# A change to a kernel

A Trainium2 kernel in raw Bass. Each change is traced through the code before it is run; then its result is given, and at the end why.

## The inputs

From the reference program:

~~~python
D_MODEL = 1024
BATCH = 1
SEQ = 512
DEPTH = 1
DEC_BATCH = 8
DEC_SEQ = 1
PAST_LEN = 2048
PAGE_SIZE = 128
EPS = 1e-6
POOL_WINDOWS = (2, 4, 8, 16)
N_POOL_GROUPS = len(POOL_WINDOWS)
D_POOL = D_MODEL
POOL_GROUP = D_POOL // N_POOL_GROUPS
POOL_HIST = max(POOL_WINDOWS) - 1
ATT_GROUPS = ((128, 1), (512, 4), (2048, 16))
N_ATT_GROUPS = len(ATT_GROUPS)
N_SLOTS = 8
HEAD_DIM = 64
N_HEADS = N_ATT_GROUPS * N_SLOTS
D_ATT = N_HEADS * HEAD_DIM
D_ATT_OUT = N_SLOTS * HEAD_DIM
D_FF = 2816
CONV_W = 3
D_IN = D_POOL + 3 * D_ATT + 2 * D_MODEL
IN_SPLITS = (D_POOL, D_POOL + D_ATT, D_POOL + 2 * D_ATT, D_POOL + 3 * D_ATT, D_POOL + 3 * D_ATT + D_MODEL)
kernel_name = 'hybrid_pool_dilated_attn_convffn_step'
_drawn_inputs = setup_inputs
def setup_inputs(seed: int = 0) -> dict:
    key = jax.random.key(seed)
    ks = jax.random.split(key, 28)
    f32 = jnp.float32
    def nrm(k, shape, s=1.0):
        return jax.random.normal(k, shape, f32) * s
    def gain(k):
        return 1.0 + nrm(k, (DEPTH, D_MODEL), 0.05)
    L = [min(win, PAST_LEN) for win, _ in ATT_GROUPS]
    return {
        'x_prompt': nrm(ks[0], (BATCH, SEQ, D_MODEL)),
        'x_sample': nrm(ks[1], (DEC_BATCH, DEC_SEQ, D_MODEL)),
        'c_prompt': nrm(ks[2], (BATCH, D_MODEL)),
        'c_sample': nrm(ks[3], (DEC_BATCH, D_MODEL)),
        'cache_k_w128': nrm(ks[4], (DEPTH, DEC_BATCH, L[0], N_SLOTS, HEAD_DIM)),
        'cache_v_w128': nrm(ks[5], (DEPTH, DEC_BATCH, L[0], N_SLOTS, HEAD_DIM)),
        'cache_k_w512': nrm(ks[6], (DEPTH, DEC_BATCH, L[1], N_SLOTS, HEAD_DIM)),
        'cache_v_w512': nrm(ks[7], (DEPTH, DEC_BATCH, L[1], N_SLOTS, HEAD_DIM)),
        'cache_k_w2048': nrm(ks[8], (DEPTH, DEC_BATCH, L[2], N_SLOTS, HEAD_DIM)),
        'cache_v_w2048': nrm(ks[9], (DEPTH, DEC_BATCH, L[2], N_SLOTS, HEAD_DIM)),
        'state_pool': nrm(ks[10], (DEPTH, DEC_BATCH, POOL_HIST, D_POOL)),
        'state_conv': nrm(ks[11], (DEPTH, DEC_BATCH, CONV_W - 1, 2 * D_FF)),
        'w_ada': nrm(ks[12], (DEPTH, D_MODEL, 6 * D_MODEL), 0.5 * D_MODEL ** -0.5),
        'b_ada': nrm(ks[13], (DEPTH, 6 * D_MODEL), 0.01),
        'g_pre_mix': gain(ks[14]),
        'g_post_mix': gain(ks[15]),
        'g_pre_ffn': gain(ks[16]),
        'g_post_ffn': gain(ks[17]),
        'w_in': nrm(ks[18], (DEPTH, D_MODEL, D_IN), D_MODEL ** -0.5),
        'w_pool_map': nrm(ks[19], (DEPTH, N_POOL_GROUPS, POOL_GROUP, POOL_GROUP), POOL_GROUP ** -0.5),
        'pool_scale': 1.0 + nrm(ks[20], (DEPTH, D_POOL), 0.1),
        'w_proj_pool': nrm(ks[21], (DEPTH, D_POOL, D_MODEL), D_POOL ** -0.5),
        'w_proj_att': nrm(ks[22], (DEPTH, D_ATT_OUT, D_MODEL), D_ATT_OUT ** -0.5),
        'w_out': nrm(ks[23], (DEPTH, D_MODEL, D_MODEL), D_MODEL ** -0.5),
        'w_up': nrm(ks[24], (DEPTH, D_MODEL, 2 * D_FF), D_MODEL ** -0.5),
        'w_conv': nrm(ks[25], (DEPTH, CONV_W, 2 * D_FF), CONV_W ** -0.5),
        'b_conv': nrm(ks[26], (DEPTH, 2 * D_FF), 0.01),
        'w_down': nrm(ks[27], (DEPTH, D_FF, D_MODEL), D_FF ** -0.5),
    }
def setup_inputs(seed=0):
    import zlib
    import numpy as np
    out = dict(_drawn_inputs(seed))
    spreads = {}
    factors = {'b_ada': 3.604, 'g_post_mix': 4.027, 'g_post_ffn': 4.133, 'b_conv': 8.0}
    for name, (base, spread) in spreads.items():
        noise = np.random.default_rng([zlib.crc32(name.encode()), seed]).standard_normal(out[name].shape)
        drawn = base * np.exp(spread * noise) if base else spread * noise
        out[name] = jnp.asarray(drawn.astype(out[name].dtype))
    for name, factor in factors.items():
        out[name] = (out[name] * factor).astype(out[name].dtype)
    return out
~~~

## The kernel

This version passes the check below. Parts that the changes do not touch are left out, as marked.

~~~python
from contextlib import ExitStack
import concourse.bass as bass
from concourse import mybir
F32 = mybir.dt.float32
F32R = mybir.dt.float32r
BF16 = mybir.dt.bfloat16
ALU = mybir.AluOpType
ACT = mybir.ActivationFunctionType
AX_X = mybir.AxisListType.X
P = 128
D = 1024
KT = D // P
TP = 512
NB = 8
TC = TP + NB
HALF = TC // 2
NS, HD = 8, 64
DA = NS * HD
DILS = (1, 4, 16)
NG = len(DILS)
# ... lines 21 to 25 left out
FT = FF // P
EPS = 1e-6
NEG = -1e30
BIG = 3e38
NADA = 6 * KT
MC = NB + 1
# ... lines 32 to 48 left out
SADA = 8
# ... lines 50 to 67 left out
def program(nc, ins, outs):
# ... lines 69 to 72 left out
    with ExitStack() as ctx:
        def sem(name):
            return ctx.enter_context(nc.semaphore(name))
# ... lines 76 to 78 left out
        def region(nbytes):
            at = top[0]
# ... lines 81 to 83 left out
        def put(name, shape, dt, at):
            return nc.alloc_sbuf_tensor_at(name, [P, *shape], dt, offset=at)
        def new(name, shape, dt=F32):
            n = 2 if dt == BF16 else 4
            for s in shape:
                n *= s
            return put(name, shape, dt, region(n))
        FULL = KT * TC * 4
        r_act = region(2 * FULL)
        act_hi, act_lo = put("act_hi", [KT, TC], F32R, r_act), put("act_lo", [KT, TC], F32R, r_act + FULL)
        ffn = put("ffn", [KT, TC], F32, r_act)
        r_x = region(FULL)
        xT = put("xT", [KT, TC], F32, r_x)
# ... lines 97 to 101 left out
        x_rows = put("x_rows", [4, D], F32, r_z)
        xs_rows = put("xs_rows", [D], F32, r_z + FULL)
        c_rows, c_tanh, c_silu = (put(n, [D], F32, r_z + FULL + 4096 * i) for i, n in ((1, "c_rows"), (2, "c_tanh"), (3, "c_silu")))
        r_u = region(FULL)
        uT = put("uT", [KT, TC], F32, r_u)
# ... lines 107 to 114 left out
        ada_rows = new("ada_rows", [2, 2, P])
        r_ada = region(4 * UW * 4)
        vec_rows = put("vec_rows", [3, P], F32, r_ada)
# ... lines 118 to 127 left out
        def ada_slot(s):
            return ada_raw[s if s < SADA else 2 if s == SADA else 8 + s % 2 if s < OADA else 10 + s % 2]
        r_s = top[0]
        S = new("S", [2, 2, 256])
        PT = new("PT", [2, 512])
# ... lines 133 to 138 stand in the diff
        mod = new("mod", [NADA, MC])
        siluT = new("siluT", [KT * MC + 32 - MC])
        fold4 = new("fold4", [MC])
        sel = new("sel", [NG * NB], F32R)
        own_head, own_sample = new("own_head", [NS]), new("own_sample", [NB])
        vec = new("vec", [3 * 88])
        a_m, a_f, gg_m, gg_f = (new(n, [KT, MC]) for n in ("a_m", "a_f", "gg_m", "gg_f"))
        ident, ones = new("ident", [P]), new("ones", [1])
        smpT = new("smpT", [PAIRS, 9, NB])
        u_tail = new("u_tail", [KT, TAIL])
# ... lines 149 to 155 stand in the diff
        picked, stat_t = new("picked", [16, 4]), new("stat_t", [4, 2, 2])
        gap, wgt, share = new("gap", [2, 2, 4]), new("wgt", [2, 2, 4]), new("share", [2, 2, 4])
        total, rtotal = new("total", [2, 4]), new("rtotal", [2, 4])
        small = new("small", [KT, NB])
        seed = new("seed", [14])
# ... lines 161 to 189 left out
        hu_rows = put("hu_rows", [CONV_TAIL, P], F32, r_cv)
        y_rows = put("y_rows", [4, D], F32, r_ff)
        ys_rows = put("ys_rows", [D], F32, r_ff + 16384)
        acc = [psum("acc0", [P, 2, 512]), psum("acc1", [P, 2, 512])]
# ... lines 194 to 206 stand in the diff
            return x.rearrange("p (r a i) -> p a i r", r=NR, a=2)
        def in_time(x):
            return x.rearrange("p a (i r) -> p a i r", r=NR)
        def blk(x, i):
# ... lines 211 to 213 left out
        raw_full = [sem(f"raw_full{i}") for i in range(RAW)]
        ada_in = [sem(f"ada_in{i}") for i in range(8)]
        kS_full = [sem(f"kS_full{i}") for i in range(4)]
        vS_full = sem("vS_full")
        ada_done, ada_rowed, folded, ada_out = sem("ada_done"), sem("ada_rowed"), sem("folded"), sem("ada_out")
        q_split, q_cast, q_out, pr_zeroed, pv_done = sem("q_split"), sem("q_cast"), sem("q_out"), sem("pr_zeroed"), sem("pv_done")
        masks_ready, o_rowed = sem("masks_ready"), sem("o_rowed")
# ... lines 221 to 228 stand in the diff
            sem(x) for x in ("c_tanhed", "c_ready", "silu_turned", "silu_out", "vec_turned", "vec_out"))
        xs_loaded = sem("xs_loaded")
        x_turned, x_out, xs_turned, xs_out, hist_turned, hist_ready = (
            sem(x) for x in ("x_turned", "x_out", "xs_turned", "xs_out", "hist_turned", "hist_ready"))
        squared, summed, mean_ready, std_ready, rooted, rs_ready = (
            sem(x) for x in ("squared", "summed", "mean_ready", "std_ready", "rooted", "rs_ready"))
        xr_ready, gained, us_ready = sem("xr_ready"), sem("gained"), sem("us_ready")
        u_ready, act_ready, act_split, x_upd = sem("u_ready"), sem("act_ready"), sem("act_split"), sem("x_upd")
        v_turned, k_turned, v_nat, k_nat = sem("v_turned"), sem("k_turned"), sem("v_nat"), sem("k_nat")
        v_out, k_out = [sem(f"v_out{g}") for g in range(NG)], [sem(f"k_out{i}") for i in range(2)]
        stepped, maxed, expd, turned, copied, o_taken = (
            sem(x) for x in ("stepped", "maxed", "expd", "turned", "copied", "o_taken"))
        stat_moved, gap_ready, wgt_ready, share_ready, share_spread, o_joined, o_hid, o_lod = (
            sem(x) for x in ("stat_moved", "gap_ready", "wgt_ready", "share_ready", "share_spread", "o_joined", "o_hid", "o_lod"))
        smpT_ready, rows_turned, smp_ready, smp_stored, smp_back, new_rows = (
            sem(x) for x in ("smpT_ready", "rows_turned", "smp_ready", "smp_stored", "smp_back", "new_rows"))
        tail_turned, tail_ready, tail_stored = sem("tail_turned"), sem("tail_ready"), sem("tail_stored")
        pooled_split, mixed_hid, merged, merged_split = sem("pooled_split"), sem("mixed_hid"), sem("merged"), sem("merged_split")
        prod_done, score_sum, smp_in, smp_max, smp_exp = sem("prod_done"), sem("score_sum"), sem("smp_in"), sem("smp_max"), sem("smp_exp")
        o_new_ready, smp_turned, pr_ready, smp_summed, os_hid, os_lod = (
            sem(x) for x in ("o_new_ready", "smp_turned", "pr_ready", "smp_summed", "os_hid", "os_lod"))
        conv_used, conv_turned, ssqd = sem("conv_used"), sem("conv_turned"), sem("ssqd")
        tap1, taps, hu_tailed, gelud, gated, g_hid, g_lod = (
            sem(x) for x in ("tap1", "taps", "hu_tailed", "gelud", "gated", "g_hid", "g_lod"))
        hu_turned, hu_rowed, y_turned, ys_turned, y_ready, ys_ready, y_out = (
            sem(x) for x in ("hu_turned", "hu_rowed", "y_turned", "ys_turned", "y_ready", "ys_ready", "y_out"))
        silu_zeroed, copy_done, rows_done = sem("silu_zeroed"), sem("copy_done"), sem("rows_done")
# ... lines 256 to 263 left out
        def _(sp):
# ... lines 265 to 271 left out
            def ada_load(s):
                if s == SADA:
                    sp.wait_ge(ada_done, 3)
                if s == SADA + 1:
                    sp.wait_ge(ada_done, SADA)
                if s >= SADA + 2:
                    sp.wait_ge(ada_done, s - 1)
                sp.dma_start(ada_slot(s)[:, :, :], block_of(w_ada, ADA[s] * 2 * P, 2 * P)).then_inc(ada_in[s % 8], 16)
# ... lines 280 to 293 left out
                sp.dma_start(rows_of(p, g, 1), vN[:, g, :, :] if g else vN[:, 0, 3, :]).then_inc(v_out[g], 16)
            def store_k(p, g):
                i = p * NG + g
                sp.wait_ge(k_nat, i + 1)
# ... lines 298 to 304 stand in the diff
            for i, n in enumerate(("g_pre_mix", "g_post_mix", "g_pre_ffn", "g_post_ffn", "pool_scale")):
                sp.dma_start(vec_rows[48 + 8 * i:56 + 8 * i, 0, :], rows(ins[n])).then_inc(vec_loaded, 16)
            wc = rows(ins["w_conv"][0])
            sp.dma_start(vec_rows[0:88, 1, :], wc[0:88, :]).then_inc(vec_loaded, 16)
            sp.dma_start(vec_rows[0:44, 2, :], wc[88:132, :]).then_inc(vec_loaded, 16)
            sp.dma_start(vec_rows[44:88, 2, :], rows(ins["b_conv"])).then_inc(vec_loaded, 16)
            def pair_unit(n):
                _, p, k = UNITS[n]
                if k < 9:
                    g, part = divmod(k, 3)
                    at = p * P + (D + part * NG * DA + g * DA)
                elif k < 11:
                    at = p * 2 * P + (k - 9) * P
                else:
                    at = p * 2 * P + (D + 3 * NG * DA + (k - 11) // 2 * D + (k - 11) % 2 * P)
# ... lines 320 to 326 left out
            sp.dma_start(hist_rows[0:NB * POOL_HIST, :], ins["state_pool"][0].rearrange("b t n -> (b t) n")).then_inc(hist_loaded, 16)
# ... lines 328 to 440 left out
                    unit(("down", m, part), tiles(w_down)[:, r0:r1, m * P:(m + 1) * P])
# ... lines 442 to 463 left out
        def _(pool):
# ... lines 465 to 485 left out
            def sum_tiles(base, first):
                for k in range(KT):
                    pool.wait_ge(squared, first + k + 1)
                    if k == 0:
                        pool.tensor_copy(ssq[:, :], sq[:, 0, :]).then_inc(ssqd, 1)
# ... lines 491 to 497 stand in the diff
                evacuated(pool, ("pair", gi, 10))
                t0 = 2 * gi
                step(pool.tensor_copy(u_tail[:, t0:t0 + 2, :], uT[:, t0:t0 + 2, TP - POOL_HIST:TC]))
                for t in (t0, t0 + 1):
                    u = uT[:, t, 0:TP]
                    step(pool.tensor_copy(pw[:, 0, 16:17], uT[:, t, 0:1]))
# ... lines 504 to 522 left out
            for i in range(6):
                pool.wait_ge(kS_full[i % 4], 16 * (i // 4 + 1))
                pool.wait_ge(q_out, 4 * i + 4)
                pool.tensor_tensor(kS[i][:, :, :], kS[i][:, :, :], qB[i % 2][:, :, :], ALU.mult).then_inc(prod_done, 1)
            pool.wait_ge(prod_done, 6)
            pool.memset(prT[:, :, :], 0.0).then_inc(pr_zeroed, 1)
# ... lines 529 to 535 stand in the diff
                    evacuated(pool, ("up", i, half))
                    pool.tensor_copy(hu_tail[:, i + half * FT:i + half * FT + 1, :], he[half][i % 2][:, 2 + TP - 2:2 + TC].unsqueeze(1)).then_inc(hu_tailed, 1)
        @block.scalar
        def _(act):
            def split(n):
                if n >= len(UNITS):
                    return
                act.wait_ge(raw_full[n % RAW], 16 * (n // RAW + 1))
                if n >= HL:
                    act.wait_ge(unit_done, n - HL + 1)
                act.activation(w_hi[:, n % HL, 0:unit_cols(n)], raw[:, n % RAW, 0:unit_cols(n)], ACT.Copy).then_inc(hi_ready, 1)
            def free(s):
                return acc_free[SUM[s] % 2]
            def of(s):
                return accv[SUM[s] % 2]
            act.wait_ge(c_loaded, 32)
            act.activation(c_tanh[0:MC, :], c_rows[0:MC, :], ACT.Tanh, scale=0.5).then_inc(c_tanhed, 1)
# ... lines 553 to 570 stand in the diff
            def modulate(u, a, shift0, before, us, k):
                act.wait_ge(xr_ready, before + k + 1)
                act.activation(u[:, k, 0:TP], u[:, k, 0:TP], ACT.Identity, bias=mod[:, shift0 + k, PROMPT:MC], scale=a[:, k, PROMPT:MC]).then_inc(u_ready, 1)
                act.wait_ge(u_ready, before + k + 1)
# ... lines 575 to 583 stand in the diff
                modulate(uT, a_m, 0, 0, k // 2 + 1, k)
            def step(p, j):
                if 1 <= j <= STEPS:
                    t = p * STEPS + j - 1
                    act.wait_ge(turned, t + 1)
# ... lines 589 to 591 left out
                    act.activation(dst, src, ACT.Copy).then_inc(copied, 1)
# ... lines 593 to 601 left out
            def joined(p):
                act.wait_ge(o_joined, p + 1)
                act.activation(o_hi[:, p, 0:TP], oU[:, 0, :], ACT.Copy).then_inc(o_hid, 1)
# ... lines 605 to 653 left out
            for pos, (what, m) in enumerate(MID):
# ... lines 655 to 662 left out
                if what == "map":
                    for q in range(4):
# ... lines 665 to 669 left out
                        act.activation(halves(mix_hi[:, i, :]), of(("map", i)), ACT.Identity, scale=vec[:, 80 + i:81 + i]).then_inc(mixed_hid, 1)
# ... lines 671 to 676 left out
                def merged_hi(i):
                    act.wait_ge(merged, i + 1)
                    act.activation(act_hi[:, i, :], tha[:, i, :], ACT.Copy).then_inc(act_ready, 1)
# ... lines 680 to 685 left out
                if (what, m) == ("map", 1):
                    act.wait_ge(tail_turned, 1)
                    act.wait_ge(q_cast, 4)
                    act.activation(tail_rows[0:TAIL, :], psT[0:TAIL, :], ACT.Copy).then_inc(tail_ready, 1)
                if (what, m) == ("pp", 7):
                    act.wait_ge(smp_summed, 1)
                    act.activation(o_hi[:, :, TP:TC], psT[:, 0:PAIRS * NB].rearrange("p (a b) -> p a b", a=PAIRS), ACT.Copy).then_inc(os_hid, 1)
            for m in range(8):
                s = ("out", m)
                done(act, ("out", m, 0))
# ... lines 696 to 708 stand in the diff
                modulate(norm_u, a_f, 24, KT, 5, k)
            act.activation(seed[:, 13:14], eps[:, :], ACT.Gelu_apprx_tanh)
            for i in range(FT):
                m = i % 2
# ... lines 713 to 728 left out
                act.activation(g_hi[:, i, :], gm[m][:, :], ACT.Copy).then_inc(g_hid, 1)
            for m in range(8):
                for part in range(3):
                    done(act, ("down", m, part))
                    split(N["down", m, part] + 2)
# ... lines 734 to 740 stand in the diff
                        act.wait_ge(hu_turned, i + 1)
                        act.activation(hu_rows[0:2 * FT, 5 * i:5 * i + 5, :].rearrange("p a b -> p (a b)"), t[0:2 * FT, 0:5 * P], ACT.Copy).then_inc(hu_rowed, 1)
            root(4)
            for k in range(KT):
                act.wait_ge(y_turned, k + 1)
                act.activation(y_rows[:, :, k * P:(k + 1) * P], psT[:, 512 * (k % 2):512 * (k % 2) + 512].rearrange("p (a b) -> p a b", a=4),
                               ACT.Copy).then_inc(y_ready, 1)
            act.wait_ge(ys_turned, 1)
            act.activation(ys_rows[0:NB, :], acc[0][0:NB, :, :].rearrange("p a b -> p (a b)"), ACT.Copy).then_inc(ys_ready, 1)
        @block.vector
        def _(dve):
            n = [0]
            def mark(ins_):
                n[0] += 1
                ins_.then_inc(dve_step, 1)
                return n[0]
            def mine():
                dve.wait_ge(dve_step, n[0])
            def split(n):
                if n >= len(UNITS):
                    return
                dve.wait_ge(hi_ready, n + 1)
                cols = unit_cols(n)
                if n >= HL:
                    dve.wait_ge(unit_done, n - HL + 1)
                dve.tensor_tensor(w_lo[:, n % HL, 0:cols], raw[:, n % RAW, 0:cols], w_hi[:, n % HL, 0:cols].bitcast(F32), ALU.subtract).then_inc(lo_ready, 1)
            def free(s):
                return acc_free[SUM[s] % 2]
            def of(s):
                return accv[SUM[s] % 2]
            def ada_evac(s):
# ... lines 772 to 782 stand in the diff
                return dve.scalar_tensor_tensor(dst[:, k0:k0 + nk, :], mod[:, scale0 + k0:scale0 + k0 + nk, :], plus, v, ALU.add, ALU.mult)
            dve.memset(siluT[:, KT * MC:], 0.0).then_inc(silu_zeroed, 1)
            dve.wait_ge(c_tanhed, 1)
            dve.scalar_tensor_tensor(c_silu[0:MC, :], c_tanh[0:MC, :], 1.0, c_rows[0:MC, :], ALU.add, ALU.mult).then_inc(c_ready, 1)
            dve.wait_ge(pool_k, 1)
            dve.tensor_reduce(fold4[:, :], ident[:, :].rearrange("p (j c) -> p c j", j=4)[:, 0:MC, :], AX_X, ALU.add)
# ... lines 789 to 791 left out
            dve.tensor_reduce(own_sample[bs, :], ident[bs, bs].rearrange("p (b h) -> p b h", h=NS), AX_X, ALU.add).then_inc(masks_ready, 1)
            mark(dve.tensor_reduce(ind4[:, 0, :], ident[:, :].rearrange("p (a b) -> p b a", b=4), AX_X, ALU.add))
            mine()
            mark(dve.tensor_scalar(ind4[:, 1, :], ind4[:, 0, :], -NEG, NEG, ALU.mult, ALU.add))
            mine()
            mark(dve.tensor_copy(near[:, :].rearrange("p (i r) -> p i r", r=NR), ident[:, :].unsqueeze(2).to_broadcast([P, P, NR])))
# ... lines 798 to 811 stand in the diff
                mark(dve.scalar_tensor_tensor(h, v, -0.5, r0, ALU.mult, ALU.mult))
                mine()
                mark(dve.tensor_tensor(nrm[:, 4, :], h, r0, ALU.mult))
                mine()
                dve.scalar_tensor_tensor(r1, nrm[:, 4, :], 1.5, r0, ALU.add, ALU.mult).then_inc(rooted, 1)
            def lo_of(u, k, base):
# ... lines 818 to 843 stand in the diff
                win = 2 ** (gi + 1)
                at = gi // 2 * 512 + gi % 2 * 240
                src = psT[:, at:at + 240].rearrange("p (k b t) -> p k b t", k=2, b=NB)[:, :, :, 16 - win:]
                ins_ = dve.tensor_reduce(hist_sum[:, 2 * gi:2 * gi + 2, :], src, AX_X, ALU.add)
# ... lines 848 to 974 left out
            for pos, (what, m) in enumerate(MID):
# ... lines 976 to 1015 left out
                if what == "pa":
                    for q in range(2):
# ... lines 1018 to 1025 left out
                        dve.scalar_tensor_tensor(v, v, 1.0, of(("pa", i)), ALU.add, ALU.mult).then_inc(free(("pa", i)), 1)
# ... lines 1027 to 1030 left out
            for j in range(2):
                src = psT[:, 512 * j:512 * j + NB * 2 * FT].rearrange("p (b m) -> p b m", b=NB)
                w = vec[:, 88 + 44 * j:132 + 44 * j].unsqueeze(1).to_broadcast([P, NB, 2 * FT])
                dve.tensor_tensor(cst[:, j, :].rearrange("p (b m) -> p b m", b=NB), src, w, ALU.mult).then_inc(conv_used, 1)
            dve.wait_ge(conv_used, 2)
            mark(dve.tensor_tensor(hsc[:, :, :].rearrange("p b m -> p (b m)"), cst[:, 0, :], cst[:, 1, :], ALU.add))
            mark(dve.memset(ssq[:, :], 0.0))
            mine()
            def add_square(s, base, m):
                evacuated(dve, s)
                if m:
                    dve.wait_ge(ssqd, base + m)
# ... lines 1043 to 1049 stand in the diff
                    modulation(OADA + m - 5)
            def post_norm(src, gg, roots):
                inverse_root(roots)
                dve.wait_ge(rs_ready, roots)
                mark(dve.tensor_tensor(small[:, :, :], src[:, :, TP:TC], rs_s(roots).unsqueeze(1).to_broadcast([P, KT, NB]), ALU.mult))
                mine()
# ... lines 1056 to 1058 left out
                for k in range(KT):
                    mark(dve.scalar_tensor_tensor(src[:, k, 0:TP], src[:, k, 0:TP], gg[:, k, PROMPT:MC], rs_p(roots), ALU.mult, ALU.mult))
                    mine()
                    dve.tensor_tensor(xT[:, k, 0:TP], xT[:, k, 0:TP], src[:, k, 0:TP], ALU.add).then_inc(x_upd, 1)
            modulation(OADA + 3)
            post_norm(mixT, gg_m, 2)
            dve.wait_ge(ada_out, OADA + 4)
# ... lines 1066 to 1075 left out
            for k in range(KT + 2):
                if k < KT:
                    dve.tensor_tensor(norm_u[:, k, 0:TP], xT[:, k, 0:TP], rs_p(3), ALU.mult).then_inc(xr_ready, 1)
# ... lines 1079 to 1082 left out
            for i in range(FT):
                m = i % 2
                for half in range(2):
# ... lines 1086 to 1091 left out
                    dve.scalar_tensor_tensor(c[:, 0:TP], h[:, 1:1 + TP], w1, c[:, 0:TP], ALU.mult, ALU.add).then_inc(tap1, 1)
                    dve.wait_ge(tap1, e + 1)
                    dve.scalar_tensor_tensor(c[:, 0:TP], h[:, 0:TP], w0, c[:, 0:TP], ALU.mult, ALU.add).then_inc(taps, 1)
                    split(N[s] + 2)
                dve.wait_ge(gelud, i + 1)
                dve.wait_ge(taps, 2 * i + 2)
                dve.tensor_tensor(gm[m][:, :], gm[m][:, :], cv[1][m][:, :], ALU.mult).then_inc(gated, 1)
                dve.wait_ge(g_hid, i + 1)
                dve.tensor_tensor(g_lo[:, i, :], gm[m][:, :], g_hi[:, i, :].bitcast(F32), ALU.subtract).then_inc(g_lod, 1)
# ... lines 1101 to 1107 stand in the diff
            def blocks(s, slot, pairs, hi, lo, first=True, last=True):
                b = SUM[s] % 2
                for i, (blk_, t) in enumerate(pairs):
                    wh, wl = w_hi[:, slot, blk_ * P:(blk_ + 1) * P], w_lo[:, slot, blk_ * P:(blk_ + 1) * P]
                    for j, (w, x) in enumerate(((wh, hi), (wh, lo), (wl, hi))):
                        for half in range(2):
                            ins_ = pe.matmul(acc[b][:, half, 0:HALF], w, x[:, t, half * HALF:(half + 1) * HALF],
                                             start=first and i == 0 and j == 0, stop=last and i == len(pairs) - 1 and j == 2)
                return ins_
            def ready(u):
                pe.wait_ge(lo_ready, N[u] + 1)
                return N[u] % HL
# ... lines 1120 to 1123 left out
            def first_bank_read():
                if put_in["scores"]:
                    pe.wait_ge(maxed, put_in["scores"])
                if put_in["adas"]:
                    pe.wait_ge(ada_rowed, put_in["adas"])
            def second_bank_read():
                if put_in["scores"]:
                    pe.wait_ge(maxed, put_in["scores"])
                if put_in["values"]:
                    pe.wait_ge(o_taken, put_in["values"])
                if put_in["folds"]:
                    pe.wait_ge(ada_out, put_in["folds"])
                if put_in["stats"]:
# ... lines 1137 to 1152 stand in the diff
            pe.wait_ge(c_ready, 1)
# ... lines 1154 to 1167 stand in the diff
                    ins_ = pe.matmul(psR[:, j:j + 1], ssq[:, at:at + P], ones[:, :], start=True, stop=True)
                ins_.then_inc(summed, 1)
            def spread(n):
                pe.wait_ge(rooted, n)
# ... lines 1172 to 1209 stand in the diff
                ins_ = pe.transpose(psT[:, at:at + NB * POOL_HIST], hist_rows[0:NB * POOL_HIST, k * P:(k + 1) * P],
                                    ident[0:NB * POOL_HIST, 0:NB * POOL_HIST])
            ins_.then_inc(hist_turned, 1)
            def step(p, j):
                t, i = p * STEPS + j, j - 2
                if j < STEPS:
# ... lines 1216 to 1223 left out
                    for c in range(1 if j < 4 else 2):
                        for h in range(2):
                            rows = slice(64 * h, 64 * h + 64)
                            at = 512 * h
# ... lines 1228 to 1279 left out
            def spread_shares(p):
# ... lines 1281 to 1284 left out
                for g in range(2):
                    for b in range(4):
                        for h in range(2):
                            at = 512 * g + b * P
# ... lines 1289 to 1354 left out
            def sample_values():
                pe.wait_ge(pr_ready, 1)
                for i in range(6):
                    g, h = divmod(i, 2)
                    pe.wait_ge(vS_full, 96)
                    for j in range(4):
                        b = 4 * h + j
                        at = (NB * NS - NS) + (NB * NS - NS) * b
# ... lines 1363 to 1371 left out
            for pos, (what, m) in enumerate(MID):
# ... lines 1373 to 1391 left out
                if what == "pp":
# ... lines 1393 to 1402 left out
                    blocks(("pp", m), slot, [(i, i) for i in range(KT // 2, KT)], mix_hi, mix_lo, first=False).then_inc(unit_done, 1)
# ... lines 1404 to 1407 left out
                if what == "pa":
                    if m == 0:
                        pe.wait_ge(os_lod, 1)
                    for q in range(2):
                        take(("pa", 2 * m + q))
                        ins_ = blocks(("pa", 2 * m + q), slot, [(2 * kt + q, kt) for kt in range(4)], o_hi, o_lo)
                        ins_.then_inc(unit_done if q else part_done, 1)
            pe.wait_ge(conv_loaded, 16)
            for j in range(2):
                for b in range(NB):
                    at = 512 * j + b * 2 * FT
                    ins_ = pe.transpose(psT[:, at:at + 2 * FT], conv_rows[0:2 * FT, 2 * b + j, :], ident[0:2 * FT, 0:2 * FT])
            ins_.then_inc(conv_turned, 1)
            for m in range(8):
                slot = ready(("out", m, 0))
                take(("out", m))
                if m == 0:
                    pe.wait_ge(merged_split, 8)
                blocks(("out", m), slot, [(i, i) for i in range(KT)], act_hi, act_lo).then_inc(unit_done, 1)
                if m >= 4:
# ... lines 1428 to 1439 stand in the diff
            for i in range(FT):
                for half in range(2):
                    s = ("up", i, half)
                    slot = ready(s)
                    take(s)
                    if i == 0 and half == 0:
                        for k in range(KT):
                            pe.wait_ge(act_split, 8 + k + 1)
# ... lines 1448 to 1450 left out
                    ins_.then_inc(unit_done, 1)
            for m in range(8):
                for part in range(3):
# ... lines 1454 to 1459 left out
                    t0 = 8 * part
                    blocks(("down", m), slot, [(i, t0 + i) for i in range(min(8, FT - t0))], g_hi, g_lo, first=part == 0, last=part == 2).then_inc(unit_done, 1)
                if m == 5:
                    pe.wait_ge(hu_tailed, 2 * FT)
                    for j in range(CONV_TAIL):
                        t, at = (psS, psT)[j // 5], j % 5 * P
# ... lines 1466 to 1472 stand in the diff
            for k in range(KT):
                pe.wait_ge(x_upd, KT + k + 1)
                if k >= 2:
                    pe.wait_ge(y_ready, k - 1)
                for t in range(4):
                    at = 512 * (k % 2) + t * P
# ... lines 1479 to 1483 left out
def kernel(**inputs):
# ... lines 1485 to 1488 left out
    arrays, ins = {}, {}
    for name, a in inputs.items():
        a = np.ascontiguousarray(a)
        arrays[f"in_{name}"] = a
        ins[name] = nc.dram_tensor(f"in_{name}", a.shape, mybir.dt.from_np(a.dtype), kind="ExternalInput").ap()
    names = []
    def out(name, *shape):
        names.append(f"out_{name}")
        return nc.dram_tensor(f"out_{name}", shape, F32, kind="ExternalOutput").ap()
# ... lines 1498 to 1505 left out
~~~

## The check

Each version is built for the chip and then run in the instruction-level simulator with its race detector on. The run must end, and the outputs must be finite and agree with the reference within bounds. A version can fail by a data race, a semaphore race, a deadlock, NaN or inf, wrong values, a read of memory that it has not written, or a refusal by the build. The simulator fills memory that was never written with NaN and refuses most reads of bytes that still belong to an earlier tile.

## Change 1, to the kernel above

~~~diff
--- before.py
+++ after.py
@@ -133,6 +133,7 @@
         oU = new("oU", [2, TP])
         mask = new("mask", [4, P], BF16)
         region(1600)
+        x_sq = put("x_sq", [2, D], F32, r_s)
         sq, ssq = put("sq", [2, TC], F32, r_s), put("ssq", [TC], F32, r_s + 2 * TC * 4)
         r_pw = region(2 * (16 + TP) * 4)
         pw = put("pw", [2, 16 + TP], F32, r_pw)
@@ -149,7 +150,7 @@
         hist_sum = new("hist_sum", [KT, NB])
         inv_count = new("inv_count", [16])
         eps = new("eps", [1])
-        nrm = new("nrm", [6, 5])
+        nrm, x_sum = new("nrm", [6, 5]), new("x_sum", [5])
         ind4 = new("ind4", [2, 4])
         near = new("near", [TP])
         stat = new("stat", [2, 2, 2, 4])
@@ -194,13 +195,14 @@
         psS = psum("psS", [P, 1024])
         psT = psum("psT", [P, 1024])
         psA, psO, psM, psE = psS[:, 256:512], psS[:, 768:896], psS[:, 896:896 + 2 * MC], psS[:, 928:992]
+        psA_first, psM_first = [psA, psS[:, 512:768]], [psS[:, 896 + 2 * MC * i:896 + 2 * MC * (i + 1)] for i in range(2)]
         psR = acc[1][:, 0, 400:405]
         accv = [a[:, :, 0:HALF] for a in acc]
         roots = {1: psT, 2: psS, 3: psS, 4: psS}
         def rs_p(n):
             return roots[n][:, 0:TP]
         def rs_s(n):
-            return roots[n][:, TP + P - NB:TP + P]
+            return roots[n][:, TP:TP + NB] if n == 1 else roots[n][:, TP + P - NB:TP + P]
         def halves(x):
             return x.rearrange("p (a b) -> p a b", a=2)
         def by_class(x):
@@ -221,8 +223,9 @@
         hi_ready, lo_ready = sem("hi_ready"), sem("lo_ready")
         unit_done, part_done = sem("unit_done"), sem("part_done")
         acc_free = [sem("acc_free0"), sem("acc_free1")]
-        c_loaded, vec_loaded, x_loaded, hist_loaded, conv_loaded = (
-            sem(x) for x in ("c_loaded", "vec_loaded", "x_loaded", "hist_loaded", "conv_loaded"))
+        c_loaded, vec_loaded, hist_loaded, conv_loaded = (
+            sem(x) for x in ("c_loaded", "vec_loaded", "hist_loaded", "conv_loaded"))
+        x_loaded, x_summed = [sem(f"x_loaded{t}") for t in range(4)], sem("x_summed")
         pool_k, pool_step, pooled = sem("pool_constants"), sem("pool_step"), sem("pooled")
         dve_step = sem("dve_step")
         c_tanhed, c_ready, silu_turned, silu_out, vec_turned, vec_out = (
@@ -298,7 +301,8 @@
                 sp.dma_start(rows_of(p, g, 0), kN[:, i % 2, :, :] if g else kN[:, i % 2, 0, :]).then_inc(k_out[i % 2], 16)
             sp.dma_start(c_rows[0:NB, :], ins["c_sample"]).then_inc(c_loaded, 16)
             sp.dma_start(c_rows[NB:MC, :], ins["c_prompt"]).then_inc(c_loaded, 16)
-            sp.dma_start(x_rows[:, :, :], ins["x_prompt"][0].rearrange("(t p) n -> p t n", p=P)).then_inc(x_loaded, 16)
+            for t in range(4):
+                sp.dma_start(x_rows[:, t, :], ins["x_prompt"][0, t * P:(t + 1) * P]).then_inc(x_loaded[t], 16)
             sp.dma_start(xs_rows[0:NB, :], ins["x_sample"].rearrange("b t n -> (b t) n")).then_inc(xs_loaded, 16)
             rows = lambda x: x.rearrange("a (m c) -> (a m) c", c=P)
             sp.dma_start(vec_rows[0:48, 0, :], rows(ins["b_ada"])).then_inc(vec_loaded, 16)
@@ -491,7 +495,6 @@
                     else:
                         pool.wait_ge(ssqd, base + k)
                         pool.tensor_tensor(ssq[:, :], ssq[:, :], sq[:, k % 2, :], ALU.add).then_inc(ssqd, 1)
-            sum_tiles(0, 0)
             for gi in range(4):
                 win = 2 ** (gi + 1)
                 evacuated(pool, ("pair", gi, 9))
@@ -529,7 +532,7 @@
             for i in range(8):
                 evacuated(pool, ("pa", i))
                 pool.tensor_tensor(tha[:, i, :], tha[:, i, :], thp[:, i, :], ALU.add).then_inc(merged, 1)
-            sum_tiles(16, KT)
+            sum_tiles(8, 0)
             pool.wait_ge(tail_stored, 32)
             for i in range(FT):
                 for half in range(2):
@@ -553,18 +556,14 @@
             act.wait_ge(silu_turned, 1)
             act.activation(siluT[:, 0:KT * MC].rearrange("p (k c) -> p k c", k=KT), acc[1][:, 0, 0:KT * MC].rearrange("p (k c) -> p k c", k=KT),
                            ACT.Copy, scale=0.5).then_inc(silu_out, 1)
+            for i in range(8):
+                t, k0 = i // 2, i % 2 * 4
+                act.wait_ge(x_turned, i + 1)
+                act.activation(xT[:, k0:k0 + 4, t * P:(t + 1) * P], psT[:, 512 * (i % 2):512 * (i % 2) + 512].rearrange("p (a b) -> p a b", a=4), ACT.Copy).then_inc(x_out, 1)
             act.wait_ge(xs_turned, 1)
             act.activation(xT[:, :, TP:TC], acc[0][:, 1, 256:256 + KT * NB].rearrange("p (a b) -> p a b", a=KT), ACT.Copy).then_inc(xs_out, 1)
             act.wait_ge(vec_turned, 1)
             act.activation(vec[:, :], acc[1][:, 1, 0:3 * 88], ACT.Copy).then_inc(vec_out, 1)
-            act.wait_ge(xs_out, 1)
-            for k in range(KT):
-                act.wait_ge(x_turned, k + 1)
-                act.activation(xT[:, k, 0:TP], psT[:, 512 * (k % 2):512 * (k % 2) + 512], ACT.Copy).then_inc(x_out, 1)
-                act.wait_ge(x_out, k + 1)
-                if k >= 2:
-                    act.wait_ge(ssqd, k - 1)
-                act.activation(sq[:, k % 2, :], xT[:, k, :], ACT.Square).then_inc(squared, 1)
             def root(n):
                 act.wait_ge(mean_ready, n)
                 act.activation(nrm[:, 1, :], nrm[:, 0, :], ACT.Sqrt).then_inc(std_ready, 1)
@@ -575,9 +574,9 @@
                 act.wait_ge(us_ready, us)
                 act.activation(act_hi[:, k, :], u[:, k, :], ACT.Copy).then_inc(act_ready, 1)
             root(1)
-            act.activation(seed[:, 12:13], eps[:, :], ACT.Tanh)
             split(0)
             split(1)
+            act.activation(seed[:, 12:13], eps[:, :], ACT.Tanh)
             for k in range(KT):
                 if k % 2 == 0:
                     act.wait_ge(gained, k // 2 + 1)
@@ -696,13 +695,13 @@
                 split(N["out", m, 0] + 2)
                 act.activation(halves(mixT[:, m, :]), of(s), ACT.Copy, scale=0.5)
                 if m >= 2:
-                    act.wait_ge(ssqd, 8 + m - 1)
+                    act.wait_ge(ssqd, m - 1)
                 act.activation(halves(sq[:, m % 2, :]), of(s), ACT.Square, scale=0.5).then_inc(free(s), 1)
             root(2)
             for k in range(KT):
                 act.wait_ge(x_upd, k + 1)
                 if k >= 2:
-                    act.wait_ge(ssqd, 16 + k - 1)
+                    act.wait_ge(ssqd, 8 + k - 1)
                 act.activation(sq[:, k % 2, :], xT[:, k, :], ACT.Square).then_inc(squared, 1)
             root(3)
             for k in range(KT):
@@ -734,7 +733,7 @@
                 s = ("down", m)
                 act.activation(halves(ffn[:, m, :]), of(s), ACT.Copy)
                 if m >= 2:
-                    act.wait_ge(ssqd, 24 + m - 1)
+                    act.wait_ge(ssqd, 16 + m - 1)
                 act.activation(halves(sq[:, m % 2, :]), of(s), ACT.Square).then_inc(free(s), 1)
                 if m == 5:
                     for i, t in enumerate((psS, psT)):
@@ -772,11 +771,11 @@
                 dve.wait_ge(ada_done, s + 1)
                 if s >= 2:
                     dve.wait_ge(folded, s - 1)
-                dve.tensor_copy(ada_rows[:, s % 2, :, :].rearrange("p a b -> p (a b)"), psA).then_inc(ada_rowed, 1)
+                dve.tensor_copy(ada_rows[:, s % 2, :, :].rearrange("p a b -> p (a b)"), psA_first[s % 2] if s < SADA else psA).then_inc(ada_rowed, 1)
             def modulation(s):
                 dve.wait_ge(folded, s + 1)
                 t0 = 2 * ADA[s]
-                dve.tensor_tensor(mod[:, t0:t0 + 2, :], psM.rearrange("p (a b) -> p a b", b=MC), vec[:, t0:t0 + 2].unsqueeze(2).to_broadcast([P, 2, MC]),
+                dve.tensor_tensor(mod[:, t0:t0 + 2, :], (psM_first[s % 2] if s < SADA else psM).rearrange("p (a b) -> p a b", b=MC), vec[:, t0:t0 + 2].unsqueeze(2).to_broadcast([P, 2, MC]),
                                   ALU.add).then_inc(ada_out, 1)
             def gains(dst, k0, nk, scale0, g0, plus):
                 v = vec[:, g0 + k0:g0 + k0 + nk].unsqueeze(2).to_broadcast([P, nk, MC])
@@ -798,14 +797,24 @@
             dve.wait_ge(pool_k, 2)
             m3 = mask[:, 3, :].rearrange("p (a b) -> p a b", b=4)
             mark(dve.tensor_tensor(m3, m3, ind4[:, 1, :].unsqueeze(1).to_broadcast([P, 32, 4]), ALU.add))
-            dve.wait_ge(vec_out, 1)
-            for s in range(2):
-                ada_evac(s)
-                modulation(s)
+            mark(dve.memset(x_sum[:, :], 1.0))
+            mine()
+            for t in range(4):
+                dve.wait_ge(x_loaded[t], 16)
+                if t >= 2:
+                    dve.wait_ge(x_summed, t - 1)
+                dve.tensor_tensor_reduce(x_sq[:, t % 2, :], x_rows[:, t, :], x_rows[:, t, :], 1.0, 0.0, ALU.mult, ALU.add,
+                                         x_sum[:, t:t + 1]).then_inc(x_summed, 1)
+            dve.wait_ge(xs_loaded, 16)
+            dve.wait_ge(x_summed, 3)
+            dve.tensor_tensor_reduce(x_sq[0:NB, 0, :], xs_rows[0:NB, :], xs_rows[0:NB, :], 1.0, 0.0, ALU.mult, ALU.add, x_sum[0:NB, 4:5]).then_inc(x_summed, 1)
             def inverse_root(n):
                 v, r0, h, r1 = nrm[:, 0, :], nrm[:, 2, :], nrm[:, 3, :], nrm[:, 5, :]
-                dve.wait_ge(summed, n)
-                dve.tensor_scalar(v, psR, 1.0 / D, EPS, ALU.mult, ALU.add).then_inc(mean_ready, 1)
+                if n == 1:
+                    dve.wait_ge(x_summed, 5)
+                else:
+                    dve.wait_ge(summed, n - 1)
+                dve.tensor_scalar(v, x_sum[:, :] if n == 1 else psR, 1.0 / D, EPS, ALU.mult, ALU.add).then_inc(mean_ready, 1)
                 dve.wait_ge(std_ready, n)
                 mark(dve.reciprocal(r0, nrm[:, 1, :]))
                 mine()
@@ -818,26 +827,32 @@
                 dve.wait_ge(act_ready, base + k + 1)
                 dve.tensor_tensor(act_lo[:, k, :], u[:, k, :], act_hi[:, k, :].bitcast(F32), ALU.subtract).then_inc(act_split, 1)
             inverse_root(1)
+            dve.wait_ge(vec_out, 1)
+            for s in range(2):
+                ada_evac(s)
             dve.wait_ge(rs_ready, 1)
+            dve.wait_ge(xs_out, 1)
             mark(dve.tensor_tensor(small[:, :, :], xT[:, :, TP:TC], rs_s(1).unsqueeze(1).to_broadcast([P, KT, NB]), ALU.mult))
-            for k in range(KT):
-                dve.tensor_tensor(uT[:, k, 0:TP], xT[:, k, 0:TP], rs_p(1), ALU.mult).then_inc(xr_ready, 1)
             mine()
-            split(0)
-            split(1)
             for j in range(4):
                 c = slice(2 * j, 2 * j + 2)
-                if j:
-                    for s in (2 * j, 2 * j + 1):
-                        ada_evac(s)
-                        modulation(s)
+                for s in (2 * j, 2 * j + 1):
+                    modulation(s)
                 dve.wait_ge(ada_out, 2 * j + 2)
                 gains(a_m, 2 * j, 2, 8, 48, 1.0).then_inc(gained, 1)
+                for k in (2 * j, 2 * j + 1):
+                    dve.tensor_tensor(uT[:, k, 0:TP], xT[:, k, 0:TP], rs_p(1), ALU.mult).then_inc(xr_ready, 1)
                 dve.wait_ge(gained, j + 1)
                 mark(dve.tensor_tensor(small[:, c, :], small[:, c, :], a_m[:, c, 0:NB], ALU.mult))
                 mine()
                 dve.tensor_tensor(uT[:, c, TP:TC], small[:, c, :], mod[:, c, 0:NB], ALU.add).then_inc(us_ready, 1)
+                if j == 0:
+                    split(0)
+                    split(1)
                 lo_of(uT, 2 * j, 0)
+                if j < 3:
+                    ada_evac(2 * j + 2)
+                    ada_evac(2 * j + 3)
                 lo_of(uT, 2 * j + 1, 0)
             dve.wait_ge(hist_turned, 1)
             for gi in range(4):
@@ -1043,7 +1058,7 @@
                 dve.tensor_tensor(ssq[:, :], ssq[:, :], sq[:, m % 2, :], ALU.add).then_inc(ssqd, 1)
             for m in range(8):
                 split(N["out", m, 0] + 2)
-                add_square(("out", m), 8, m)
+                add_square(("out", m), 0, m)
                 if m >= 4:
                     ada_evac(OADA + m - 4)
                 if m >= 5:
@@ -1101,7 +1116,7 @@
             for m in range(8):
                 for part in range(3):
                     split(N["down", m, part] + 2)
-                add_square(("down", m), 24, m)
+                add_square(("down", m), 16, m)
             post_norm(ffn, gg_f, 4)
         @block.tensor
         def _(pe):
@@ -1137,16 +1152,26 @@
                     pe.wait_ge(gap_ready, put_in["stats"])
             def ada(s):
                 pe.wait_ge(ada_in[s % 8], 16 * (s // 8 + 1))
-                first_bank_read()
+                out = psA
+                if s >= SADA:
+                    first_bank_read()
+                else:
+                    out = psA_first[s % 2]
+                    if s >= 2:
+                        pe.wait_ge(ada_rowed, s - 1)
+                    if s >= 2 and s % 2:
+                        pe.wait_ge(ada_out, s - 1)
                 for k in range(KT):
-                    ins_ = pe.matmul(psA[32 * (k % 4):32 * (k % 4) + 32, :], siluT[:, MC * k:MC * k + 32], ada_slot(s)[:, k, :], start=k < 4, stop=k >= 4)
+                    ins_ = pe.matmul(out[32 * (k % 4):32 * (k % 4) + 32, :], siluT[:, MC * k:MC * k + 32], ada_slot(s)[:, k, :], start=k < 4, stop=k >= 4)
                 ins_.then_inc(ada_done, 1)
                 put_in["adas"] = s + 1
             def fold(s):
-                pe.wait_ge(ada_rowed, s + 1)
-                second_bank_read()
+                pe.wait_ge(ada_rowed, (s | 1) + 1 if s < SADA else s + 1)
+                if s % 2 == 0 or s >= SADA:
+                    second_bank_read()
+                out = psM_first[s % 2] if s < SADA else psM
                 for i in range(2):
-                    ins_ = pe.matmul(psM[:, i * MC:(i + 1) * MC], ada_rows[:, s % 2, i, :], fold4[:, :], start=True, stop=True)
+                    ins_ = pe.matmul(out[:, i * MC:(i + 1) * MC], ada_rows[:, s % 2, i, :], fold4[:, :], start=True, stop=True)
                 ins_.then_inc(folded, 1)
                 put_in["folds"] = s + 1
             pe.wait_ge(pool_k, 1)
@@ -1154,14 +1179,6 @@
             for k in range(KT):
                 ins_ = pe.transpose(acc[1][:, 0, k * MC:(k + 1) * MC], c_silu[0:MC, k * P:(k + 1) * P], ident[0:MC, 0:MC])
             ins_.then_inc(silu_turned, 1)
-            pe.wait_ge(xs_loaded, 16)
-            for k in range(KT):
-                ins_ = pe.transpose(acc[0][:, 1, 256 + k * NB:256 + (k + 1) * NB], xs_rows[0:NB, k * P:(k + 1) * P], ident[0:NB, 0:NB])
-            ins_.then_inc(xs_turned, 1)
-            pe.wait_ge(vec_loaded, 16 * 9)
-            for i in range(3):
-                ins_ = pe.transpose(acc[1][:, 1, 88 * i:88 * i + 88], vec_rows[0:88, i, :], ident[0:88, 0:88])
-            ins_.then_inc(vec_turned, 1)
             def sum_columns():
                 for j in range(5):
                     at = j * P if j < 4 else TC - P
@@ -1172,38 +1189,53 @@
                 for j in range(5):
                     ins_ = pe.transpose(roots[n][:, j * P:(j + 1) * P], nrm[:, 5, j:j + 1].to_broadcast([P, P]), ident[:, :])
                 ins_.then_inc(rs_ready, 1)
-            pe.wait_ge(x_loaded, 16)
+            for i in range(8):
+                t, k0 = i // 2, i % 2 * 4
+                if i % 2 == 0:
+                    pe.wait_ge(x_loaded[t], 16)
+                if i >= 2:
+                    pe.wait_ge(x_out, i - 1)
+                for k in range(4):
+                    at = 512 * (i % 2) + k * P
+                    ins_ = pe.transpose(psT[:, at:at + P], x_rows[:, t, (k0 + k) * P:(k0 + k + 1) * P], ident[:, :])
+                ins_.then_inc(x_turned, 1)
+            pe.wait_ge(xs_loaded, 16)
             for k in range(KT):
-                if k >= 2:
-                    pe.wait_ge(x_out, k - 1)
-                for i in range(4):
-                    at = 512 * (k % 2) + i * P
-                    ins_ = pe.transpose(psT[:, at:at + P], x_rows[:, i, k * P:(k + 1) * P], ident[:, :])
-                ins_.then_inc(x_turned, 1)
-                if k == 5:
-                    pe.wait_ge(silu_out, 1)
-                    pe.wait_ge(silu_zeroed, 1)
-                    ada(0)
-            fold(0)
+                ins_ = pe.transpose(acc[0][:, 1, 256 + k * NB:256 + (k + 1) * NB], xs_rows[0:NB, k * P:(k + 1) * P], ident[0:NB, 0:NB])
+            ins_.then_inc(xs_turned, 1)
+            pe.wait_ge(vec_loaded, 16 * 9)
+            for i in range(3):
+                ins_ = pe.transpose(acc[1][:, 1, 88 * i:88 * i + 88], vec_rows[0:88, i, :], ident[0:88, 0:88])
+            ins_.then_inc(vec_turned, 1)
+            pe.wait_ge(silu_out, 1)
+            pe.wait_ge(silu_zeroed, 1)
+            ada(0)
             ada(1)
-            fold(1)
-            pe.wait_ge(ssqd, 8)
-            pe.wait_ge(vec_out, 1)
-            sum_columns()
             pe.wait_ge(x_out, 8)
             spread(1)
-            first = [ready(("pair", 0, k)) for k in range(2)]
-            for j in range(4):
+            fold(0)
+            fold(1)
+            ada(2)
+            ada(3)
+            def first_units(t):
+                if t == 0:
+                    pe.wait_ge(xs_out, 1)
+                    pe.wait_ge(vec_out, 1)
+                pe.wait_ge(act_split, t + 1)
+                for k in range(2):
+                    ins_ = blocks(("pair", 0, k), ready(("pair", 0, k)), [(t, t)], act_hi, act_lo, first=t == 0, last=t == KT - 1)
+                    if t == KT - 1:
+                        ins_.then_inc(unit_done, 1)
+            for j in range(1, 4):
+                first_units(2 * j - 2)
+                fold(2 * j)
+                fold(2 * j + 1)
+                first_units(2 * j - 1)
                 if j < 3:
-                    for s in (2 * j + 2, 2 * j + 3):
-                        ada(s)
-                        fold(s)
-                for t in (2 * j, 2 * j + 1):
-                    pe.wait_ge(act_split, t + 1)
-                    for k in range(2):
-                        ins_ = blocks(("pair", 0, k), first[k], [(t, t)], act_hi, act_lo, first=t == 0, last=t == KT - 1)
-                        if t == KT - 1:
-                            ins_.then_inc(unit_done, 1)
+                    ada(2 * j + 2)
+                    ada(2 * j + 3)
+            first_units(6)
+            first_units(7)
             pe.wait_ge(hist_loaded, 16)
             for k in range(KT):
                 at = (k % 4) * NB * POOL_HIST + 512 * (k // 4)
@@ -1428,12 +1460,12 @@
                     ada(OADA + m - 4)
                 if m >= 5:
                     fold(OADA + m - 5)
-            pe.wait_ge(ssqd, 16)
+            pe.wait_ge(ssqd, 8)
             sum_columns()
             fold(OADA + 3)
             pe.wait_ge(ada_rowed, OADA + 4)
             spread(2)
-            pe.wait_ge(ssqd, 24)
+            pe.wait_ge(ssqd, 16)
             sum_columns()
             pe.wait_ge(ada_out, OADA + 4)
             spread(3)
@@ -1466,7 +1498,7 @@
                         ins_ = pe.transpose(t[0:2 * FT, at:at + P], hu_tail[:, :, j], ident[:, :])
                         if j % 5 == 4:
                             ins_.then_inc(hu_turned, 1)
-            pe.wait_ge(ssqd, 32)
+            pe.wait_ge(ssqd, 24)
             sum_columns()
             pe.wait_ge(hu_rowed, 2)
             spread(4)
~~~

### Trace

1. Hunks in order.
   - SBUF: `x_sq` [2, D] is put at `r_s`, and `x_sum` [5] is new.
   - PSUM names: `psA_first` is psS 256:512 and 512:768. `psM_first` is psS 896:914 and 914:932. `rs_s(1)` moves to psT 512:520.
   - Semaphores: `x_loaded` becomes four, and `x_summed` is new.
   - SP: four x loads.
   - Pool: `sum_tiles(0, 0)` is gone, and the later call becomes `(8, 0)`.
   - ACT: x copies go per token tile, the first squares are gone, the seed Tanh moves, and `ssqd` bases drop by 8.
   - DVE: sums of squares from rows; evacuations, modulations and products of the first part are reordered; bases drop by 8.
   - PE: `ada`, `fold`, x transposes, `spread(1)` and the first units are reordered; `ssqd` waits drop by 8.

2. Does `x_sq` cover live bytes? It takes 2 * 1024 * 4 = 8192 bytes. `S` is 4096 and `PT` is 4096, so it ends where `PT` ends. `mask` lies after `oU`, outside it. The attention tensors are written after the first units, and those need `act_split`, which DVE raises after the reductions.

3. Row sums. `x_sum` is set to 1.0, then `mine()`. For t = 0 and 1 each waits its own `x_loaded[t]` at 16. t = 2 reuses slot 0 after `x_summed` 1, and t = 3 reuses slot 1 after 2. The sample row reuses slot 0 after 3, when t = 2 has finished. `inverse_root(1)` waits for 5. Each reduction has its own column. Both tensor inputs start in the same quadrant, in SBUF. The argument order of `tensor_tensor_reduce` is not printed elsewhere; it looks regular.

4. Is the sample statistic in the right place? Column 4 holds samples on partitions 0 to 7, with 1.0 elsewhere. `spread(1)` transposes column 4 into psT 512:640, so sample b is at 512 + b. `rs_s(1)` reads `TP:TP + NB`, which matches. Rounds 2 to 4 keep samples at the end, as `sum_columns` takes `TC - P`.

5. Counts. `ssqd` now gets 8 from "out", 8 from `sum_tiles(8, 0)` and 8 from "down". PE waits 8, 16 and 24; ACT waits `m - 1`, `8 + k - 1` and `16 + m - 1`. `squared` has only the eight increments after `root(2)`, and Pool waits for 1 to 8. `summed` rises three times, and rounds 2, 3 and 4 wait for 1, 2 and 3. The removed first round takes its waits with it consistently.

6. The x transposes. i = 0 writes psT bank 0 and i = 1 bank 1. i = 2 waits `x_out` 1, so copy 0 is done; i = 7 waits 6, so copy 5 is done. ACT copies to `xT[:, k0:k0 + 4, t * P:(t + 1) * P]`, matching the transposed blocks. `spread(1)` follows `x_out` 8, so DVE, which waits `rs_ready`, also has all of `xT`; `xs_out` is waited for separately. The history transposes overwrite psT only after `act_split` 8, which follows the last product from `rs_p(1)`.

7. Is there a cycle? PE passes the transposes with ACT's help and does ada(0) and ada(1). DVE's `inverse_root(1)` needs ACT's `root(1)`, which needs the x, sample and vector transposes. PE then waits for `rooted` 1. DVE evacuates 0 and 1 and waits `rs_ready`. PE folds 0 and 1, and ada(3) waits `ada_out` 2, given by j = 0. `first_units(0)` needs `act_split` 1; then DVE evacuates 2 and 3, whose adas were already issued. In the middle, ada(5) waits `ada_out` 4, given by modulations 2 and 3 after folds 2 and 3. The last ones, fold(6) and fold(7), need `ada_rowed` 8, given in j = 2. No cycle appears.

8. Banks of psS: columns 0:512 are one bank and 512:1024 the other. ada(1) therefore writes the bank that holds both `psM_first` slots. fold(0) waits `(s | 1) + 1` = 2 on `ada_rowed`, so DVE has finished reading ada(1) there. ada(3) waits `ada_out` 2, so modulations 0 and 1 are finished. fold(2) waits `ada_rowed` 4 and, through `second_bank_read`, `ada_out` 2. These hold.

9. What separates fold(1) from modulation(0)? fold(0) writes psS 896:914 and increments `folded` to 1. DVE's `modulation(0)` waits only `dve.wait_ge(folded, s + 1)`, that is 1, and then reads 896:914. PE goes straight to fold(1). Its wait is `ada_rowed` 2, already met before fold(0). The guard `if s % 2 == 0 or s >= SADA: second_bank_read()` skips the call at s = 1, so there is no wait on `ada_out` 1. fold(1) writes 914:932 while DVE may be reading 896:914.

10. Does another wait order them? DVE before modulation(0) waits `rs_ready` 1, which precedes fold(0) on PE, and `xs_out`. Neither says that fold(1) is finished. PE waits for `ada_out` 2 only at ada(3), after fold(1). Nothing orders the pair. The bytes are disjoint, but both are in one 2 KiB bank on all quadrants. The Trainium skill's PSUM page states that a TensorE write and a VectorE read on one bank and quadrant collide even at disjoint columns, and that guarding must go by bank.

11. Is the overlap realistic? After `rs_ready`, PE runs two short matmuls, then two more. DVE runs one small product, then wakes at `folded` 1. The windows lie side by side. The same missing wait holds for fold(3), fold(5) and fold(7) against modulations 2, 4 and 6. The previous code called `second_bank_read` in every fold, so fold(1) waited for `ada_out` 1. Two slots remove the byte overlap, not the bank overlap.

12. Remaining places. `ada_rows` slots: `ada_evac(2)` waits `folded` 1 and `ada_evac(3)` waits 2, enough. The accumulators: `first_units(0)` waits `xs_out` and `vec_out`, and `silu_out` was waited for earlier. Later overwriters of `x_rows` are in left-out lines and cannot be judged.

13. Weighing: counts, values and progress hold. The unordered pair of step 9 is the first fault expected: a PE write by fold(1) against DVE's read in modulation(0), in the second bank of psS. The forecast is a bank conflict reported as a data race. The doubt is whether the detector judges by bank for disjoint columns, or only on actual overlap.

Verdict before the run: it fails with a data race (chance of passing: 27 in 100).

### Result

The version failed with a data race.

~~~text
PsumBankConflict: PSUM bank conflict (core 0): DVE READ(psS) and the earlier PE WRITE(psS) both use PSUM bank 5, partitions 0-31, and nothing orders them: the earlier instruction is PE instruction #76 and engine DVE is only synchronized with PE instructions through #74.
Prior Instruction I-4537 :  PE Matmult out=[dt.float32@psS_set+923:[[1024, 128], [1, 9]]] in=[dt.float32@fold4_98_set:[[9, 128], [1, 9]], dt.float32@ada_rows_71_set+384:[[512, 128], [1, 128]]] start_tensor_calc=True stop_tensor_calc=True tile_size=(128, 128) tile_position=(0, 0)  update:S[folded]++1
Current Instruction I-2780 : DVE TensorTensor wait:S[folded]>=1 out=[dt.float32@mod_96_set:[[432, 128], [1, 18]]] in=[dt.float32@psS_set+896:[[1024, 128], [1, 18]], dt.float32@vec_102_set:[[264, 128], [1, 2], [0, 9]]] op=AluOpType.add  update:S[ada_out]++1
~~~

## Trying a fix

Step 9 found it: PE #76, writing psS+923 from `ada_rows`+384, ends fold(1); #74 ends fold(0). DVE's read at psS+896 is modulation(0), admitted at `folded` 1. Even-numbered modulations below `SADA` need both folds of their pair; waiting there keeps `psM_first` and adjacent folds.

~~~diff
--- before.py
+++ after.py
@@ -774,5 +774,5 @@
                 dve.tensor_copy(ada_rows[:, s % 2, :, :].rearrange("p a b -> p (a b)"), psA_first[s % 2] if s < SADA else psA).then_inc(ada_rowed, 1)
             def modulation(s):
-                dve.wait_ge(folded, s + 1)
+                dve.wait_ge(folded, (s | 1) + 1 if s < SADA else s + 1)
                 t0 = 2 * ADA[s]
                 dve.tensor_tensor(mod[:, t0:t0 + 2, :], (psM_first[s % 2] if s < SADA else psM).rearrange("p (a b) -> p a b", b=MC), vec[:, t0:t0 + 2].unsqueeze(2).to_broadcast([P, 2, MC]),
~~~

Modulations 0, 2, 4 and 6 now wait for `folded` 2, 4, 6 and 8, so no fold of the pair is open during the read. The second fold needs only `ada_rowed`, which DVE has already raised, so no cycle forms. The next writer of that bank, ada(3), ada(5) or fold(2j), waits for `ada_out`. A second fault hidden behind this one, perhaps in left-out lines, remains the main risk. Chance of passing: 83 in 100.

The patched version passed the check.

The run confirms that the wait closes the conflict and adds no deadlock; the patched version was not run on a chip. It cures the fault, giving up only an overlap of an even modulation with its pair's second fold, which the shared bank forbids. The one expression serves all four pairs. The forecast's list "ada(3), ada(5) or fold(2j)" omits ada(7), which waits for `ada_out` 6. The hidden second fault it feared did not appear.

## Why change 1 failed

The rule is to order engines by PSUM bank and quadrant, not by bytes. It comes from the Trainium skill's PSUM page, which reports that a TensorE write against a VectorE read collides on the chip even at disjoint columns, with an error and wrong data. Before the change, `second_bank_read()` in every fold made fold(1) wait for `ada_out` 1. No run of this change on a chip is shown.

The trace in hindsight. The verdict was right. Step 9 decided it, with step 10 ruling out the other waits and applying the bank rule. Step 13's doubt, whether the detector judges by bank for disjoint columns, is settled: it does. Step 11 listed the same gap for fold(3), fold(5) and fold(7) against modulations 2, 4 and 6; the patched version waits for `folded` 4, 6 and 8 there, so it has none of them. Step 3's argument order of `tensor_tensor_reduce` was a guess, and the passing run supports it. Step 12 left later overwriters of `x_rows` open for left-out lines; the passing run reports nothing there.

To carry over. When a change gives PE results two slots and drops a wait between them, compare the slots by PSUM bank and quadrant. Where they share one, check that another engine's access to one slot and the PE write of the other are ordered, in either direction.
